# A change to a kernel

A Trainium2 kernel in Tile for eight cores. Each change is traced through the code before it is run; then its result is given, and at the end why.

## The inputs

From the reference program:

~~~python
D_MODEL = 1024
BATCH = 1
SEQ = 4096
DEPTH = 1
CHUNK = 64
GLA_WIDTH = D_MODEL // 2
GLA_HEADS = 4
GLA_DV = GLA_WIDTH // GLA_HEADS
GLA_DK = GLA_DV // 2
GLA_KW = GLA_HEADS * GLA_DK
GLA_LOWRANK = 16
GLA_GATE_NORM = 16.0
HG_WIDTH = D_MODEL // 2
HG_EXPAND = 128
HG_HEADS = HG_WIDTH // HG_EXPAND
HG_DK = HG_EXPAND
HG_DV = HG_WIDTH // HG_HEADS
IN_WIDTHS = [GLA_KW, GLA_KW, GLA_WIDTH, GLA_WIDTH, GLA_LOWRANK,
             HG_WIDTH, HG_WIDTH, HG_WIDTH, HG_WIDTH, 2 * D_MODEL]
IN_TOTAL = int(sum(IN_WIDTHS))
IN_SPLITS = [int(s) for s in np.cumsum(IN_WIDTHS)[:-1]]
EPS = 1e-6
LB_FLOOR = 1e-30
kernel_name = "hybrid_gla_hgrn2_chunk_causal_adaln"
_drawn_inputs = setup_float32
def setup_float32(seed: int = 0) -> dict:
    key = jax.random.key(0)
    ks = jax.random.split(key, 16)
    D = D_MODEL
    nrm = jax.random.normal
    f32 = jnp.float32
    return {
        "x": nrm(ks[0], (BATCH, SEQ, D), f32),
        "c": nrm(ks[1], (BATCH, D), f32),
        "norm_w": 1.0 + 0.02 * nrm(ks[2], (DEPTH, D), f32),
        "ada_w": nrm(ks[3], (DEPTH, D, 3 * D), f32) * D ** -0.5,
        "ada_b": 0.02 * nrm(ks[4], (DEPTH, 3 * D), f32),
        "w_in": nrm(ks[5], (DEPTH, D, IN_TOTAL), f32) * D ** -0.5,
        "gla_wa2": nrm(ks[6], (DEPTH, GLA_LOWRANK, GLA_KW), f32) * GLA_LOWRANK ** -0.5,
        "gla_ba": 0.1 * nrm(ks[7], (DEPTH, GLA_KW), f32),
        "gla_norm_w": 1.0 + 0.02 * nrm(ks[8], (DEPTH, GLA_DV), f32),
        "hgrn_gamma": nrm(ks[9], (DEPTH, HG_WIDTH), f32),
        "hgrn_norm_w": 1.0 + 0.02 * nrm(ks[10], (DEPTH, HG_DV), f32),
        "merge_b": 0.02 * nrm(ks[11], (DEPTH, 2 * D), f32),
        "w_up_gla": nrm(ks[12], (DEPTH, GLA_WIDTH, D), f32) * GLA_WIDTH ** -0.5,
        "w_up_hgrn": nrm(ks[13], (DEPTH, HG_WIDTH, D), f32) * HG_WIDTH ** -0.5,
        "w_out": nrm(ks[14], (DEPTH, D, D), f32) * D ** -0.5,
        "final_norm_w": 1.0 + 0.02 * nrm(ks[15], (D,), f32),
    }
def setup_float32(seed=0):
    import zlib
    import numpy as np
    out = dict(_drawn_inputs(seed))
    spreads = {}
    factors = {'norm_w': 4.44,
     'gla_ba': 2.875,
     'gla_norm_w': 8.0,
     'hgrn_norm_w': 8.0,
     'merge_b': 8.0,
     'final_norm_w': 2.846}
    for name, (base, spread) in spreads.items():
        noise = np.random.default_rng([zlib.crc32(name.encode()), seed]).standard_normal(out[name].shape)
        drawn = base * np.exp(spread * noise) if base else spread * noise
        out[name] = __import__('jax').numpy.asarray(drawn.astype(out[name].dtype))
    for name, factor in factors.items():
        out[name] = (out[name] * factor).astype(out[name].dtype)
    return out
def setup_inputs():
    return {k: jnp.asarray(v).astype(jnp.bfloat16) for k, v in setup_float32(0).items()}
~~~

## The kernel

This version passes the check below.

~~~python
import math
from contextlib import ExitStack
import ml_dtypes
import numpy as np
import concourse.bass as bass
from concourse import mybir
from concourse.kernels.custom_comms.operand import DstId, remote_transfer
from concourse.libnrt import PhysicalAddress, get_dma_mask_from_physical, logical_to_physical_core_id
F32 = mybir.dt.float32
BF16 = mybir.dt.bfloat16
F32R = mybir.dt.float32r
ACT = mybir.ActivationFunctionType
ALU = mybir.AluOpType
ET = mybir.EngineType
P = 128
NB = 4
GROUPS = [list(range(8))]
C_GQ, C_GK, C_GV, C_GZ, C_LR, C_HQ, C_HF, C_HI, C_HZ, C_MG = (
    0, 256, 512, 1024, 1536, 1552, 2064, 2576, 3088, 3600)
LN_SHIFT = 50
def input_shard_spec():
    return {
        "x": (None, ("core_a", "core_b", "hbm"), None),
        "c": (None, ("core_a", "core_b", "hbm")),
        "ada_w": (None, ("core_a", "core_b", "hbm"), None),
    }
def _consts():
    ident = np.eye(P, dtype=np.float32)
    l = np.arange(P)
    tri = ((l[:, None] // 64 == l[None, :] // 64) & (l[:, None] > l[None, :])).astype(np.float32)
    ind = (l[:, None] // 64 == np.arange(2)[None, :]).astype(np.float32)
    ones = np.ones((P, P), np.float32)
    onehot = np.zeros((P, 8, 32), np.float32)
    onehot[:, np.arange(8), np.arange(8) // 4] = 1.0
    return np.concatenate([ident, tri, tri / 16, ones, ind, ind / 16, onehot.reshape(P, 256)],
                          axis=1).astype(ml_dtypes.bfloat16)
def kernel(tc, ins, outs):
    nc = tc.nc
    out = outs[0][:, :, :].flatten_outer_dims()
    ctab = nc.inline_tensor(_consts(), name="ctab")
    before = (np.arange(8)[None, :] < np.arange(8)[:, None]).astype(np.float32)
    ptab = nc.inline_tensor((np.arange(P)[:, None] % 64 == np.arange(P)[None, :] % 64).astype(np.float32), name="ptab")
    mtab = nc.inline_tensor(np.concatenate([before, 1 - before], axis=1), name="mtab")
    w_in = ins["w_in"][0, :, :].rearrange("(t p) c -> p t c", p=P)
    x_dr = ins["x"][0, :, :].rearrange("(b p) d -> p b d", p=P)
    ada = ins["ada_w"][0, :, :]
    def after(inst, dep, sync=False):
        cls = mybir.DependencyClass.Sync if sync else mybir.DependencyClass.NoSync
        tc.add_manual_dep(inst.ins, dep.ins.name,
                          mybir.DependencyInfo(cls, mybir.DependencyReason.DATA), reason="order")
    with ExitStack() as es:
        def pool(name, bufs=1, stack=es, **kw):
            return stack.enter_context(tc.tile_pool(name=name, bufs=bufs, **kw))
        es.enter_context(tc.manual_schedule(engines={ET.PE, ET.Activation, ET.DVE, ET.SP}))
        cst = pool("cst")
        wp = pool("wp", 8)
        dram = pool("dram", space=bass.MemoryType.DRAM)
        es4, es2, es1 = ExitStack(), ExitStack(), ExitStack()
        proj = pool("proj", stack=es4, reuse_waits="tile", side="right")
        st = pool("st", stack=es2, reuse_waits="tile", side="right")
        ps = pool("ps", 8, space=bass.MemoryType.PSUM)
        def bank(dtype=F32, name="bank"):
            return ps.tile([P, 512], dtype, name=name, tag="ps")
        def ctile(shape, dtype, name):
            return cst.tile(shape, dtype, name=name)
        wt = {}
        def wtile(n, cw, rows=8):
            wt[n] = wp.tile([P, rows, cw], BF16, name="w_" + n, tag="w" if cw > 32 else "wlr",
                            bufs=8 if cw > 32 else 1)
            return wt[n]
        def wload(n, cw, src, rows=8):
            return nc.sync.dma_start(out=wtile(n, cw, rows)[:], in_=src)
        es0 = ExitStack()
        early = pool("early", stack=es0)
        xs = ctile([P, NB, 1024], BF16, "xs")
        adaw = early.tile([P, 3072], BF16, name="adaw")
        whf = wtile("hf", 512)
        cT = ctile([P, 1], BF16, "cT")
        ck = ctile([P, 772], BF16, "ck")
        early_p = ctile([32, P], BF16, "early_p")
        nc.scalar.preload_act_table_set("natural_log_exp_and_others")
        nc.scalar.dma_start(out=cT[:], in_=ins["c"][0, :].rearrange("(p o) -> p o", o=1))
        nc.scalar.dma_start(out=early_p[24:32, :], in_=ins["norm_w"][0, :].rearrange("(t p) -> t p", p=P))
        nc.gpsimd.dma_start(out=early_p[0:24, :], in_=ins["ada_b"][0, :].rearrange("(t p) -> t p", p=P))
        nc.sync.dma_start(out=adaw[:, 0:1024], in_=ada[:, 0:1024])
        nc.sync.dma_start(out=xs[:, 0, 0:768], in_=x_dr[:, 0, 0:768])
        nc.sync.dma_start(out=adaw[:, 1024:2048], in_=ada[:, 1024:2048])
        nc.sync.dma_start(out=xs[:, 0, 768:1024], in_=x_dr[:, 0, 768:1024])
        nc.sync.dma_start(out=ck[:, 0:P], in_=ctab[:, 0:P])
        nc.sync.dma_start(out=xs[:, 1, :], in_=x_dr[:, 1, :])
        def load_hf(t, n):
            return nc.sync.dma_start(out=whf[:, t:t + n, :], in_=w_in[:, t:t + n, C_HF:C_HF + 512])
        load_hf(0, 1)
        load_hf(1, 1)
        idle = early.tile([P, 512], BF16, name="idle")
        nc.vector.memset(idle[:], 0.0)
        scratch = bank()
        def keep_warm(n, w=512):
            for _ in range(n):
                nc.tensor.matmul(scratch[:, 0:w], lhsT=idle[:, 0:P], rhs=idle[:, 0:w], start=True, stop=True)
        ident, tri, tri16, ones = (ck[:, i * P:(i + 1) * P] for i in range(4))
        ind, ind16 = ck[:, 512:514], ck[:, 514:516]
        onehot = ck[:, 516:772].rearrange("p (h m) -> p h m", h=8)
        small = ctile([18, P], BF16, "small")
        nc.gpsimd.dma_start(out=small[0:16, :], in_=ins["merge_b"][0, :].rearrange("(t p) -> t p", p=P))
        nc.gpsimd.dma_start(out=small[16:17, :], in_=ins["gla_norm_w"][0:1, :])
        nc.gpsimd.dma_start(out=small[17:18, :], in_=ins["hgrn_norm_w"][0:1, :])
        def const_col(v, name):
            t = ctile([P, 1], F32, name)
            nc.vector.memset(t[:], v)
            return t
        epsb = const_col(1e-6, "epsb")
        oneb = const_col(1.0, "oneb")
        lnb = const_col(1e-30 * 2.0 ** LN_SHIFT, "lnb")
        sclg = const_col(math.log(64 ** -0.5), "sclg")
        sclh = const_col(math.log(128 ** -0.5), "sclh")
        ce = ctile([P, 1], F32, "ce")
        nc.scalar.activation(ce[:], cT[:], ACT.Exp, scale=-1.0)
        nc.vector.tensor_scalar_add(ce[:], ce[:], 1.0)
        nc.vector.reciprocal(ce[:], ce[:])
        cact = ctile([P, 1], BF16, "cact")
        nc.vector.tensor_mul(cact[:], ce[:], cT[:])
        mod_mine = ctile([P, 16], F32, "mod_mine")
        mod_all = ctile([P, 9, 16], F32, "mod_all")
        smT = ctile([P, 50], F32, "smT")
        hnw = ctile([P, 1], F32, "hnw")
        mbh = ctile([P, 16], F32, "mbh")
        payt = ctile([P, 398], F32, "pay")
        ssx = ctile([P, NB, 2], F32, "ssx")
        rx = ctile([P, NB], F32, "rx")
        hT = ctile([P, 8, 512], BF16, "hT")
        modf = ctile([P, 16], F32, "modf")
        s1 = ctile([P, 8], F32, "s1")
        tps = {}
        def square_act(b, i, cs):
            junk = early.tile([P, 1024], BF16, name="junk", bufs=2)
            nc.scalar.activation(junk[:, cs], xs[:, b, cs], ACT.Square, accum_out=ssx[:, b, i:i + 1])
        def square_dve(b, i, cs):
            junk = early.tile([P, 1024], BF16, name="junkv", bufs=2)
            nc.vector.scalar_tensor_tensor(junk[:, cs], xs[:, b, cs], 1.0, xs[:, b, cs], ALU.mult, ALU.mult,
                                           accum_out=ssx[:, b, i:i + 1])
        def mean_eps(b):
            nc.vector.tensor_scalar(ssx[:, b, 0:1], ssx[:, b, 0:1], 1.0 / 1024, 1e-6, ALU.mult, ALU.add)
            return ssx[:, b, 0:1]
        def square_rows(b):
            square_act(b, 1, slice(384, 1024))
            square_dve(b, 0, slice(0, 384))
            return mean_eps(b)
        def mod_cols(pp, c0, n):
            return [nc.tensor.matmul(pp[:, i:i + 1], lhsT=adaw[:, (c0 + i) * P:(c0 + i + 1) * P], rhs=cact[:],
                                     start=True, stop=True) for i in range(n)]
        keep_warm(8)
        mp = bank()
        mod_mm = mod_cols(mp, 0, 8)
        keep_warm(2, 64)
        mod_mm += mod_cols(mp[:, 8:16], 8, 8)
        keep_warm(1, 160)
        square_act(0, 0, slice(0, 768))
        rest = mean_eps(0)
        square_act(0, 1, slice(768, 1024))
        nc.vector.tensor_copy(mod_mine[:], mp[:, 0:16])
        with tc.collective(replica_groups=GROUPS, shared_outs=[mod_all[:, 0:8, :]], sems=1) as cc:
            inc = cc.remote_dma_broadcast_einops(mod_all[:, 0:8, :], mod_mine[:], remote_sem=cc.sems[0],
                                                 repeat="R p f -> S p R f")
            mod_trigger = cc.last_trigger
            cc.wait_inc(cc.sems[0], inc, acquire=[mod_all[:, 0:8, :]])
        sp = bank(BF16)
        nc.tensor.transpose(sp[:, 0:32], early_p[:], ident[0:32, 0:32])
        nc.vector.tensor_copy(smT[:, 0:32], sp[:, 0:32])
        nc.vector.tensor_copy(mod_all[:, 8, :], sp[:, 0:16])
        after(load_hf(2, 1), mod_mm[8], sync=True)
        load_hf(3, 1)
        load_hf(4, 2)
        nc.sync.dma_start(out=xs[:, 2, :], in_=x_dr[:, 2, :])
        load_hf(6, 2)
        nc.sync.dma_start(out=xs[:, 3, :], in_=x_dr[:, 3, :])
        wlr = wtile("lr", 32)
        nc.gpsimd.memset(wlr[:, :, 16:32], 0.0)
        nc.sync.dma_start(out=wlr[:, :, 0:16], in_=w_in[:, :, C_LR:C_LR + 16])
        wload("gk", 256, w_in[:, :, C_GK:C_GK + 256])
        nc.sync.dma_start(out=adaw[:, 2048:3072], in_=ada[:, 2048:3072])
        wa2 = ctile([P, 256], BF16, "wa2")
        nc.gpsimd.memset(wa2[:], 0.0)
        for j in range(4):
            after(nc.gpsimd.dma_start(out=wa2[32 * j:32 * j + 16, :], in_=ins["gla_wa2"][0, :, :]), mod_trigger)
        after(nc.gpsimd.dma_start(out=wa2[112:113, :], in_=ins["gla_ba"][0:1, :]), mod_trigger)
        pairs = ctile([P, P], F32, "pairs")
        after(nc.gpsimd.dma_start(out=pairs[:], in_=ptab[:, :]), mod_trigger)
        nc.sync.dma_start(out=ck[:, P:772], in_=ctab[:, P:772])
        for n, c0, cw in [("gv", C_GV, 512), ("hi", C_HI, 512)]:
            wload(n, cw, w_in[:, :, c0:c0 + cw])
        pid = nc.sync.partition_id()
        maskt = ctile([P, 16], F32, "maskt")
        nc.sync.dma_start(
            out=maskt[:], in_=mtab[bass.ds(pid, 1), :].partition_broadcast(P).rearrange("p a b -> p (a b)"))
        for n, c0, cw in [("gq", C_GQ, 256), ("hq", C_HQ, 512), ("gz", C_GZ, 512), ("hz", C_HZ, 512)] + [
                ("mg%d" % i, C_MG + 512 * i, 512) for i in range(4)]:
            wload(n, cw, w_in[:, :, c0:c0 + cw])
        for n, k in (("ug", "w_up_gla"), ("uh", "w_up_hgrn")):
            wload(n, 1024, ins[k][0, :, :].rearrange("(t p) c -> p t c", p=P), rows=4)
        wo_dr = ins["w_out"][0, :, :].rearrange("(t p) c -> p t c", p=P)
        for i in range(2):
            wload("o%d" % i, 512, wo_dr[:, :, i * 512:(i + 1) * 512])
        fnw = ctile([P, 1024], BF16, "fnw")
        nc.sync.dma_start(out=fnw[:], in_=ins["final_norm_w"][:].partition_broadcast(P))
        def rstd_rows(b, rest):
            r = rx[:, b:b + 1]
            nc.scalar.activation(r, ssx[:, b, 1:2], ACT.Ln, scale=1.0 / 1024, bias=rest)
            nc.scalar.activation(r, r, ACT.Exp, scale=-0.5)
        diags = {}
        def diag_rows(b):
            diags[b] = early.tile([P, P], BF16, name="diag", bufs=2)
            nc.vector.tensor_scalar_mul(diags[b][:], ident, rx[:, b:b + 1])
        ACT_T = (2, 5, 6, 7)
        DVE_T = (0, 1, 3, 4)
        def where(b, t):
            return tps[b][1][:, ACT_T.index(t), :] if t in ACT_T else tps[b][0][:, DVE_T.index(t), :]
        def transpose_rows(b):
            tps[b] = [ps.tile([P, 4, P], F32, name="tps", tag="ps") for _ in range(2)]
            for t in range(8):
                nc.tensor.matmul(where(b, t), lhsT=xs[:, b, t * P:(t + 1) * P], rhs=diags[b][:],
                                 start=True, stop=True)
        def modulate(b, ts=range(8)):
            cols = slice(b * P, (b + 1) * P)
            for t in ts:
                src = where(b, t)
                if t in ACT_T:
                    nc.scalar.activation(hT[:, t, cols], src, ACT.Identity, scale=s1[:, t:t + 1],
                                         bias=modf[:, t:t + 1])
                else:
                    nc.vector.tensor_scalar(hT[:, t, cols], src, s1[:, t:t + 1], modf[:, t:t + 1],
                                            ALU.mult, ALU.add)
        rstd_rows(0, rest)
        diag_rows(0)
        keep_warm(2)
        keep_warm(1, 128)
        transpose_rows(0)
        keep_warm(1)
        square_act(1, 1, slice(0, 1024))
        nc.vector.tensor_reduce(modf[:], mod_all[:].rearrange("p r f -> p f r"), mybir.AxisListType.X, ALU.add)
        nc.vector.scalar_tensor_tensor(s1[:], modf[:, 8:16], 1.0, smT[:, 24:32], ALU.add, ALU.mult)
        rstd_rows(1, epsb[:])
        modulate(0, range(4))
        diag_rows(1)
        modulate(0, range(4, 8))
        sfp = pool("sfp", stack=es1, side="right", reuse_waits="tile")
        sf = [sfp.tile([P, 512], F32, name="sf%d" % b, bufs=1) for b in range(NB)]
        hf_ps = {}
        def hf(b, ts):
            if b not in hf_ps:
                hf_ps[b] = bank()
            for t in ts:
                nc.tensor.matmul(hf_ps[b][:], lhsT=hT[:, t, b * P:(b + 1) * P], rhs=whf[:, t, :],
                                 start=(t == 0), stop=(t == 7))
        def forget(b):
            nc.scalar.activation(sf[b][:], hf_ps[b][:], ACT.Sigmoid)
        hf(0, range(4))
        transpose_rows(1)
        hf(0, range(4, 6))
        modulate(1, range(4))
        rest = square_rows(2)
        modulate(1, range(4, 6))
        rstd_rows(2, rest)
        diag_rows(2)
        modulate(1, range(6, 8))
        hf(1, range(4))
        hf(0, range(6, 8))
        hf(1, range(4, 6))
        transpose_rows(2)
        rest = square_rows(3)
        modulate(2, range(5))
        rstd_rows(3, rest)
        diag_rows(3)
        modulate(2, range(5, 8))
        hf(1, range(6, 8))
        hf(2, range(4))
        transpose_rows(3)
        modulate(3)
        nc.scalar.preload_act_table_set("sigmoid_and_others")
        hf(2, range(4, 8))
        hf(3, range(8))
        for b in range(4):
            forget(b)
        nc.scalar.preload_act_table_set("natural_log_exp_and_others")
        gp = bank()
        mod_cols(gp, 16, 8)
        sp2 = bank(BF16)
        nc.tensor.transpose(sp2[:, 0:18], small[:], ident[0:18, 0:18])
        nc.vector.tensor_copy(smT[:, 32:50], sp2[:, 0:18])
        nc.vector.tensor_copy(payt[:, 390:398], gp[:, 0:8])
        nc.vector.tensor_scalar_mul(hnw[:], smT[:, 49:50], -1.0)
        biasrow = ctile([P, 1], F32, "biasrow")
        nc.vector.tensor_copy(biasrow[:], ident[:, 112:113])
        nc.vector.tensor_scalar_mul(mbh[:], smT[:, 32:48], 0.5)
        es0.close()
        def proj_nat(b, n, c0, cw):
            pp = bank()
            for t in range(8):
                nc.tensor.matmul(pp[:, 0:cw], lhsT=hT[:, t, b * P:(b + 1) * P], rhs=wt[n][:, t, c0:c0 + cw],
                                 start=(t == 0), stop=(t == 7))
            return pp
        def proj_T(n, c0, m):
            pp = bank()
            for t in range(8):
                nc.tensor.matmul(pp[0:m, :], lhsT=wt[n][:, t, c0:c0 + m], rhs=hT[:, t, :],
                                 start=(t == 0), stop=(t == 7))
            return pp
        ph = pool("ph", 2, stack=es1, reuse_waits="tile")
        sring = pool("sring", 3, stack=es1, reuse_waits="tile")
        lh = [ph.tile([P, 512], BF16, name="lh%d" % b, bufs=1) for b in range(NB)]
        lg = [ph.tile([P, 512], BF16, name="lg%d" % b, bufs=1) for b in range(2)]
        zs = proj.tile([P, 8, 512], BF16, name="zs")
        qx = proj.tile([P, 6, 512], BF16, name="qx")
        Sbf = proj.tile([P, 8, 6, P], BF16, name="Sbf")
        pay = payt[:, 0:384].bitcast(BF16)
        decay = ctile([P, 8, 6], F32, "decay")
        cumG = ctile([P, 8, 6], F32, "cumG")
        ecum = ctile([P, 8, 6], F32, "ecum")
        glr = st.tile([P, 512], BF16, name="glr")
        kraw = ph.tile([P, NB, 256], BF16, name="kraw", bufs=1)
        def lnf(b):
            lf32 = ph.tile([P, 512], F32, name="lf32")
            nc.scalar.activation(lf32[:], sf[b][:], ACT.Ln, scale=2.0 ** LN_SHIFT, bias=lnb[:])
            nc.vector.tensor_scalar_add(lh[b][:], lf32[:], -LN_SHIFT * math.log(2.0))
        def ypair(g):
            yp = bank()
            for i in range(2):
                b = 2 * g + i
                nc.tensor.matmul(yp[:, i * 256:(i + 1) * 256], lhsT=glr[:, b * P:(b + 1) * P], rhs=wa2[:],
                                 start=True, stop=True)
            ya = ph.tile([P, 512], F32, name="ya")
            nc.scalar.activation(ya[:], yp[:], ACT.Abs)
            nc.scalar.activation(ya[:], ya[:], ACT.Exp, scale=-1.0)
            nc.scalar.activation(ya[:], ya[:], ACT.Ln, bias=oneb[:])
            nc.vector.scalar_tensor_tensor(lg[g][:], yp[:], 0.0, ya[:], ALU.min, ALU.subtract)
        state, vbuf = {}, {}
        def decays(b):
            lgb = lg[b // 2][:, (b % 2) * 256:(b % 2) * 256 + 256]
            gh = bank()
            nc.tensor.matmul(gh[:], lhsT=tri, rhs=lh[b][:], start=True, stop=True)
            gg = bank()
            nc.tensor.matmul(gg[:, 0:256], lhsT=tri16, rhs=lgb, start=True, stop=True)
            for h in range(4):
                nc.tensor.matmul(gg[:, 256 + 2 * h:258 + 2 * h], lhsT=lh[b][:, h * P:(h + 1) * P], rhs=ind,
                                 start=True, stop=True)
            for h in range(2):
                nc.tensor.matmul(gg[:, 264 + 2 * h:266 + 2 * h], lhsT=lgb[:, h * P:(h + 1) * P], rhs=ind16,
                                 start=True, stop=True)
            eh = ph.tile([P, 512], F32, name="eh")
            nc.scalar.activation(eh[:], gh[:], ACT.Exp, bias=sclh[:])
            eg = ph.tile([P, 256], F32, name="eg")
            nc.scalar.activation(eg[:], gg[:, 0:256], ACT.Exp, bias=sclg[:])
            gend = gg[:, 256:268].rearrange("p (h c) -> p c h", c=2)
            nc.scalar.activation(decay[:, 2 * b:2 * b + 2, :], gend, ACT.Exp)
            kh = ph.tile([P, 512], BF16, name="kh")
            nc.vector.scalar_tensor_tensor(kh[:], sf[b][:], 1.0, eh[:], ALU.subtract, ALU.mult)
            kg = ph.tile([P, 256], BF16, name="kg")
            nc.vector.tensor_mul(kg[:], kraw[:, b, :], eg[:])
            for c in range(2):
                n = 2 * b + c
                if n == 0:
                    nc.vector.tensor_copy(cumG[:, 0, :], gend[:, 0, :])
                else:
                    nc.vector.tensor_add(cumG[:, n, :], cumG[:, n - 1, :], gend[:, c, :])
            state[b] = dict(kh=kh, kg=kg)
        def keys(g):
            pk = bank()
            for i in range(2):
                b = 2 * g + i
                for t in range(8):
                    nc.tensor.matmul(pk[:, i * 256:(i + 1) * 256], lhsT=hT[:, t, b * P:(b + 1) * P],
                                     rhs=wt["gk"][:, t, :], start=(t == 0), stop=(t == 7))
            nc.vector.tensor_copy(kraw[:, 2 * g:2 * g + 2, :], pk[:].rearrange("p (a k) -> p a k", a=2))
        def vals(b, n, dst):
            pv = proj_nat(b, n, 0, 512)
            v = ph.tile([P, 512], BF16, name=dst)
            nc.scalar.copy(v[:], pv[:])
            vbuf[b, dst] = v
        def chunk_states(b):
            kh, kg, gv, hv = state[b]["kh"], state[b]["kg"], vbuf[b, "gv"], vbuf[b, "hv"]
            dh, dg = [bank(), bank()], [bank(), bank()]
            for h in range(4):
                for q0 in (0, 64):
                    for c in range(2):
                        r = slice(64 * c, 64 * c + 64)
                        nc.tensor.matmul(dh[c][q0:q0 + 64, h * P:(h + 1) * P],
                                         lhsT=kh[r, h * P + q0:h * P + q0 + 64], rhs=hv[r, h * P:(h + 1) * P],
                                         start=True, stop=True, tile_position=(64 * c, q0))
            for g in range(4):
                q0 = 64 * (g % 2)
                for c in range(2):
                    r = slice(64 * c, 64 * c + 64)
                    nc.tensor.matmul(dg[c][q0:q0 + 64, (g // 2) * P:(g // 2 + 1) * P],
                                     lhsT=kg[r, g * 64:(g + 1) * 64], rhs=gv[r, g * P:(g + 1) * P],
                                     start=True, stop=True, tile_position=(64 * c, q0))
            for c in range(2):
                n = 2 * b + c
                last = n == 7
                S = None if last else sring.tile([P, 6, P], F32, name="S")
                for j in range(6):
                    d = dh[c][:, j * P:(j + 1) * P] if j < 4 else dg[c][:, (j - 4) * P:(j - 3) * P]
                    dst = pay[:, j * P:(j + 1) * P] if last else S[:, j, :]
                    if n == 0:
                        nc.vector.tensor_copy(dst, d)
                    else:
                        nc.vector.scalar_tensor_tensor(dst, state["S"][:, j, :], decay[:, n, j:j + 1], d,
                                                       ALU.mult, ALU.add)
                if not last:
                    nc.gpsimd.tensor_copy(Sbf[:, n, :, :], S[:])
                state["S"] = S
        plr = bank()
        for t in range(8):
            j = t // 2
            nc.tensor.matmul(plr[32 * j:32 * j + 32, :], lhsT=wt["lr"][:, t, :], rhs=hT[:, t, :],
                             start=(t % 2 == 0), stop=(t % 2 == 1), tile_position=(0, 32 * j))
        nc.vector.tensor_scalar_add(glr[:], plr[:], biasrow[:])
        lnf(0)
        keys(0)
        ypair(0)
        lnf(1)
        keys(1)
        lnf(2)
        lnf(3)
        ypair(1)
        vals(0, "gv", "gv")
        decays(0)
        vals(0, "hi", "hv")
        decays(1)
        for b in range(1, NB):
            vals(b, "gv", "gv")
            chunk_states(b - 1)
            vals(b, "hi", "hv")
            if b < NB - 1:
                decays(b + 1)
        nc.scalar.activation(ecum[:], cumG[:], ACT.Exp)
        nc.vector.tensor_copy(payt[:, 384:390], ecum[:, 7, :])
        nc.scalar.preload_act_table_set("silu_and_others")
        def queries(i):
            pq = proj_T("gq" if i < 2 else "hq", (i if i < 2 else i - 2) * P, P)
            if i < 2:
                nc.scalar.copy(qx[:, i, :], pq[:])
            else:
                nc.scalar.activation(qx[:, i, :], pq[:], ACT.Silu)
        queries(0)
        chunk_states(3)
        es1.close()
        rec = st.tile([P, 8, 398], F32, name="rec")
        with tc.collective(replica_groups=GROUPS, shared_outs=[rec[:]], sems=1) as cc:
            inc = cc.remote_dma_broadcast_einops(rec[:], payt[:], remote_sem=cc.sems[0], repeat="R p f -> S p R f")
            cc.wait_inc(cc.sems[0], inc, acquire=[rec[:]])
        apr = st.tile([P, 7, 6], F32, name="apr")
        wgt = st.tile([P, 7, 6], F32, name="wgt")
        S0 = st.tile([P, 6, P], F32, name="S0")
        gpool = pool("gpool", reuse_waits="tile")
        es3 = ExitStack()
        mid = pool("mid", stack=es3, reuse_waits="tile")
        gates = gpool.tile([P, 16, 512], BF16, name="gates")
        og = ctile([P, 8, 512], BF16, "og")
        def out_gates(i):
            pz = proj_T("gz" if i < 4 else "hz", (i % 4) * P, P)
            nc.scalar.activation(zs[:, i, :], pz[:], ACT.Silu)
        for i in range(1, 6):
            queries(i)
        for i in range(8):
            out_gates(i)
        ghalf = ctile([P, 8], F32, "ghalf")
        nc.vector.tensor_reduce(ghalf[:], rec[:, :, 390:398].rearrange("p r f -> p f r"), mybir.AxisListType.X, ALU.add)
        nc.vector.tensor_add(ghalf[:], ghalf[:], smT[:, 16:24])
        nc.vector.tensor_scalar_mul(ghalf[:], ghalf[:], 0.5)
        grow_dr = dram.tile([1, 1024], F32, name="grow_dr")
        grow = ctile([P, 1024], BF16, "grow")
        nc.gpsimd.dma_start(out=grow_dr[0, :].rearrange("(t p) -> p t", p=P), in_=ghalf[:])
        nc.gpsimd.dma_start(out=grow[:], in_=grow_dr[0:1, :].partition_broadcast(P).rearrange("p a b -> p (a b)"))
        lower = maskt[:, 0:7].unsqueeze(2).broadcast_to([P, 7, 6])
        upper = maskt[:, 8:15].unsqueeze(2).broadcast_to([P, 7, 6])
        nc.vector.tensor_mul(apr[:], rec[:, 0:7, 384:390], lower)
        nc.vector.tensor_add(apr[:], apr[:], upper)
        nc.vector.memset(wgt[:, 6, :], 1.0)
        for i in range(5, -1, -1):
            nc.vector.tensor_mul(wgt[:, i, :], wgt[:, i + 1, :], apr[:, i + 1, :])
        nc.vector.tensor_mul(wgt[:], wgt[:], lower)
        for i in range(7):
            for j in (4, 5, 0, 1):
                src = rec[:, i, j * 64:(j + 1) * 64].bitcast(BF16)
                dst = S0[:, j, :]
                if i == 0:
                    nc.vector.tensor_scalar_mul(dst, src, wgt[:, i, j:j + 1])
                else:
                    nc.vector.scalar_tensor_tensor(dst, src, wgt[:, i, j:j + 1], S0[:, j, :], ALU.mult, ALU.add)
            term = st.tile([P, 2, P], F32, name="term", bufs=2)
            acc = S0[:, 2:4, :]
            nc.gpsimd.tensor_mul(acc if i == 0 else term[:], rec[:, i, 128:256].bitcast(BF16).rearrange(
                "p (a v) -> p a v", a=2), wgt[:, i, 2:4].unsqueeze(2).broadcast_to([P, 2, P]))
            if i:
                nc.gpsimd.tensor_add(acc, acc, term[:])
        def local_state(n, j):
            return pay[:, j * P:(j + 1) * P] if n == 7 else Sbf[:, n, j, :]
        for j in (4, 5, 0, 1):
            for n in range(8):
                nc.vector.scalar_tensor_tensor(Sbf[:, n, j, :], S0[:, j, :], ecum[:, n, j:j + 1], local_state(n, j),
                                               ALU.mult, ALU.add)
        for j in (2, 3):
            carried = st.tile([P, 8, P], F32, name="carried")
            nc.gpsimd.tensor_mul(carried[:], S0[:, j:j + 1, :].broadcast_to([P, 8, P]),
                                 ecum[:, :, j:j + 1].broadcast_to([P, 8, P]))
            nc.gpsimd.tensor_add(Sbf[:, 0:7, j, :], carried[:, 0:7, :], Sbf[:, 0:7, j, :])
            folded = nc.gpsimd.tensor_add(Sbf[:, 7, j, :], carried[:, 7, :], local_state(7, j))
        for i in range(2):
            for t in range(8):
                after(nc.gpsimd.tensor_mul(wt["o%d" % i][:, t, :], wt["o%d" % i][:, t, :],
                                           grow[:, i * 512:(i + 1) * 512]), folded)
        def merge_gate(i):
            pm = bank()
            for t in range(8):
                nc.tensor.matmul(pm[:, 0:384], lhsT=wt["mg%d" % (i // 4)][:, t, (i % 4) * P:(i % 4) * P + P],
                                 rhs=hT[:, t, 0:384], start=(t == 0), stop=(t == 7))
            return lambda: nc.scalar.activation(gates[:, i, 0:384], pm[:, 0:384], ACT.Tanh, scale=0.5,
                                                bias=mbh[:, i:i + 1])
        def merge_gates_tail(i0, n):
            pm = bank()
            for k in range(n):
                i = i0 + k
                for t in range(8):
                    nc.tensor.matmul(pm[:, k * P:(k + 1) * P],
                                     lhsT=wt["mg%d" % (i // 4)][:, t, (i % 4) * P:(i % 4) * P + P],
                                     rhs=hT[:, t, 384:512], start=(t == 0), stop=(t == 7))
            for k in range(n):
                i = i0 + k
                nc.scalar.activation(gates[:, i, 384:512], pm[:, k * P:(k + 1) * P], ACT.Tanh, scale=0.5,
                                     bias=mbh[:, i:i + 1])
        sqs = [mid.tile([P, 512], BF16, name="sq%d" % h) for h in range(8)]
        def read_out(heads):
            po = {h: bank() for h in heads}
            def rows(h):
                return slice(64 * (h % 2), 64 * (h % 2) + 64) if h < 4 else slice(0, P)
            def pos(h):
                return dict(tile_position=(64 * (h % 2), 0)) if h < 4 else {}
            def src(h):
                return (h // 2, 4 + h // 2) if h < 4 else (h - 2, h - 4)
            for n in range(8):
                cs = slice(64 * n, 64 * n + 64)
                for h in heads:
                    i, j = src(h)
                    nc.tensor.matmul(po[h][:, cs], lhsT=Sbf[rows(h), n, j, :], rhs=qx[rows(h), i, cs],
                                     start=True, stop=True, **pos(h))
            for h in heads:
                nc.scalar.activation(sqs[h][:], po[h][:], ACT.Square)
                nc.vector.scalar_tensor_tensor(og[:, h, :], po[h][:], smT[:, 48:49] if h < 4 else hnw[:],
                                               zs[:, h, :], ALU.mult, ALU.mult)
        mg = iter(range(16))
        def fill(n):
            for _ in range(n):
                merge_gate(next(mg))()
        fill(1)
        read_out((0, 1))
        read_out((2, 3))
        fill(2)
        for h in range(4, 8):
            read_out((h,))
            if h < 7:
                fill(1)
        late_gate = merge_gate(next(mg))
        pn = bank()
        for h in range(8):
            nc.tensor.matmul(pn[32 * (h % 4):32 * (h % 4) + 32, :], lhsT=onehot[:, h, :], rhs=sqs[h][:],
                             start=(h < 4), stop=(h > 3), tile_position=(0, 32 * (h % 4)))
        rsb = mid.tile([P, 512], BF16, name="rsb")
        rbc = mid.tile([P, 8, 512], BF16, name="rbc")
        rs_dr = dram.tile([8, 512], BF16, name="rs_dr")
        nc.scalar.preload_act_table_set("abs_reciprocal_sqrt_and_small")
        nc.scalar.activation(rsb[:], pn[:], ACT.Abs_reciprocal_sqrt, scale=1.0 / P, bias=epsb[:])
        nc.scalar.preload_act_table_set("silu_and_others")
        late_gate()
        for g in range(4):
            nc.sync.dma_start(out=rs_dr[2 * g:2 * g + 2, :], in_=rsb[32 * g:32 * g + 2, :])
        for g in range(4):
            nc.sync.dma_start(out=rbc[:, 2 * g:2 * g + 2, :], in_=rs_dr[2 * g:2 * g + 2, :].partition_broadcast(P))
        fill(9)
        for h in (0, 4, 1, 5, 2, 6, 3, 7):
            nc.vector.tensor_mul(og[:, h, :], og[:, h, :], rbc[:, 2 * (h % 4) + h // 4, :])
        es3.close()
        es2.close()
        es4.close()
        fin = pool("fin", 2, reuse_waits="tile")
        land = pool("land", 1, reuse_waits="tile", side="right")
        arrived = [land.tile([P, 7, 1024], BF16, name="arrived%d" % b) for b in range(NB)]
        sent = [fin.tile([P, 1024], BF16, name="yo%d" % b, bufs=1) for b in range(NB)]
        x3 = fin.tile([P, 2, 512], BF16, name="x3", bufs=1)
        fnw3 = fin.tile([P, 512], BF16, name="fnw3", bufs=1)
        for h in range(2):
            cols = slice(512 * h, 512 * h + 512)
            nc.sync.dma_start(out=x3[64 * h:64 * h + 64, :, :],
                              in_=ins["x"][0, 384:512, cols].rearrange("(a p) d -> p a d", p=64))
            nc.sync.dma_start(out=fnw3[64 * h:64 * h + 64, :], in_=ins["final_norm_w"][cols].partition_broadcast(64))
        def up_merge(r0, n, mT=None, parts=(0, 4), between=None):
            rows = slice(r0, r0 + n)
            mT = mT or fin.tile([P, 8, n], BF16, name="mT%d" % n)
            for d in parts:
                up = [bank()[:, 0:4 * n] for _ in range(2)]
                for side in range(2):
                    for i in range(4):
                        for v in range(4):
                            nc.tensor.matmul(up[side][:, i * n:(i + 1) * n],
                                             lhsT=wt["ug" if side == 0 else "uh"][:, v, (d + i) * P:(d + i + 1) * P],
                                             rhs=og[:, side * 4 + v, rows], start=(v == 0), stop=(v == 3))
                        if between and side == 0 and i == 0:
                            between()
                part = []
                for side in range(2):
                    t = fin.tile([P, 4, n], BF16, name="t%d_%d" % (side, n))
                    nc.vector.scalar_tensor_tensor(t[:], gates[:, 8 * side + d:8 * side + d + 4, rows], 1.0,
                                                   up[side].rearrange("p (a r) -> p a r", a=4), ALU.add, ALU.mult)
                    part.append(t)
                nc.vector.tensor_add(mT[:, d:d + 4, :], part[0][:], part[1][:])
            return mT
        def rstd(dst, total):
            nc.scalar.activation(dst[:], total, ACT.Abs_reciprocal_sqrt, scale=1.0 / 1024, bias=epsb[:])
        def out_proj(b, mT):
            y = fin.tile([P, 1024], F32, name="y", bufs=1)
            ss = fin.tile([P, 2], F32, name="ss")
            po = [bank(), bank()]
            for t4 in (0, 4):
                for half in range(2):
                    for t in range(t4, t4 + 4):
                        nc.tensor.matmul(po[half][:], lhsT=mT[:, t, :], rhs=wt["o%d" % half][:, t, :],
                                         start=(t == 0), stop=(t == 7))
            for half in range(2):
                cs = slice(half * 512, half * 512 + 512)
                nc.vector.tensor_add(y[:, cs], po[half][:], xs[:, b, cs])
                junk2 = fin.tile([P, 512], BF16, name="junk2")
                nc.scalar.activation(junk2[:], y[:, cs], ACT.Square, accum_out=ss[:, half:half + 1])
            r = fin.tile([P, 1], F32, name="r")
            nc.vector.tensor_add(r[:], ss[:, 0:1], ss[:, 1:2])
            rstd(r, r[:])
            nc.vector.scalar_tensor_tensor(sent[b][:], y[:], r[:], fnw[:], ALU.mult, ALU.mult)
        def half_cols(po, mT, ts, cs, first):
            for t in ts:
                for h in range(2):
                    nc.tensor.matmul(po[64 * h:64 * h + 64, 0:cs.stop - cs.start], lhsT=mT[:, t, :],
                                     rhs=wt["o%d" % h][:, t, cs], start=(first and t == 0), stop=(t == 7),
                                     tile_position=(0, 64 * h))
        def add_x(po, a, cs):
            for h in range(2):
                nc.tensor.matmul(po[64 * h:64 * h + 64, 0:cs.stop - cs.start], lhsT=ident[:, 64 * h:64 * h + 64],
                                 rhs=x3[:, a, cs], start=True, stop=False, tile_position=(0, 64 * h))
        def tables(name):
            nc.scalar.preload_act_table_set(name)
        for b in range(3):
            mT = up_merge(b * P, P)
            merge_gates_tail(3 * b, 3 if b < 2 else 2)
            tables("abs_reciprocal_sqrt_and_small")
            out_proj(b, mT)
            tables("silu_and_others")
        merge_gates_tail(8, 4)
        merge_gates_tail(12, 4)
        tables("abs_reciprocal_sqrt_and_small")
        m0 = up_merge(384, 64)
        ylast = fin.tile([P, 1024], F32, name="y", bufs=1)
        ya, yb = ylast[:, 0:512], ylast[:, 512:1024]
        ss3 = fin.tile([P, 4], F32, name="ss3", bufs=1)
        yw = fin.tile([P, 512], BF16, name="yw", bufs=1)
        jlast = fin.tile([P, 512], BF16, name="junk2")
        def out_half(po, mT, cols, first, done):
            for i, cs in enumerate(cols):
                half_cols(po[i], mT, range(4), cs, first)
            for i, cs in enumerate(cols):
                half_cols(po[i], mT, range(4, 8), cs, False)
                done(i, po[i][:, 0:cs.stop - cs.start], cs)
        acols = [slice(0, 320), slice(320, 512)]
        bcols = [slice(0, 320), slice(320, 512)]
        def done_a(i, src, cs):
            nc.vector.tensor_add(yb[:, cs], src, x3[:, 0, cs])
            nc.scalar.activation(jlast[:, cs], yb[:, cs], ACT.Square, accum_out=ss3[:, i:i + 1])
            if i == 1:
                for cs in acols:
                    nc.vector.tensor_mul(ya[:, cs], yb[:, cs], fnw3[:, cs])
                nc.vector.tensor_add(ss3[:, 1:2], ss3[:, 0:1], ss3[:, 1:2])
        def done_b(i, src, cs):
            nc.scalar.activation(jlast[:, cs], src, ACT.Square, accum_out=ss3[:, 2 + i:3 + i])
            nc.vector.tensor_mul(yw[:, cs], src, fnw3[:, cs])
        out_half([bank(), bank()], m0, acols, True, done_a)
        pb = [bank() for _ in bcols]
        for i, cs in enumerate(bcols):
            add_x(pb[i], 1, cs)
        def pair_sums(cols):
            tot = bank()
            for c in cols:
                nc.tensor.matmul(tot[:, 0:1], lhsT=pairs[:].bitcast(F32R), rhs=ss3[:, c:c + 1].bitcast(F32R),
                                 start=(c == cols[0]), stop=(c == cols[-1]))
            return tot
        def scale_a():
            tot = pair_sums((1,))
            r = fin.tile([P, 1], F32, name="r")
            rstd(r, tot[:, 0:1])
            nc.scalar.activation(sent[3][:, acols[0]], ya[:, acols[0]], ACT.Copy, scale=r[:])
            nc.vector.tensor_scalar_mul(sent[3][:, acols[1]], ya[:, acols[1]], r[:])
        m1 = up_merge(448, 64, parts=(0,))
        up_merge(448, 64, m1, parts=(4,), between=scale_a)
        out_half(pb, m1, bcols, False, done_b)
        tot = pair_sums((2, 3))
        r = fin.tile([P, 1], F32, name="r")
        rstd(r, tot[:, 0:1])
        nc.vector.tensor_scalar_mul(sent[3][:, 512:1024], yw[:], r[:])
        whole = slice(0, 1024)
        units = [(b, [(slice(0, P), whole, b * P, whole)],
                  [(slice(n * i, n * i + n), whole, b * P + n * i, whole) for i in range(P // n)])
                 for b, n in ((0, 128), (1, 128), (2, 64))]
        cuts = [((0, 32), (32, 64), (64, 96), (96, 128)), ((0, 32), (32, 64), (64, 96), (96, 112), (112, 128))]
        for a in range(2):
            cols, r0 = slice(512 * a, 512 * a + 512), 3 * P + 64 * a
            halves = [slice(512 * h, 512 * h + 512) for h in range(2)]
            units.append((3, [(slice(64 * h, 64 * h + 64), cols, r0, halves[h]) for h in range(2)],
                          [(slice(p0, p1), cols, r0 + p0 % 64, halves[p0 // 64]) for p0, p1 in cuts[a]]))
        out_v = out.rearrange("(r s) d -> s r d", r=8)
        with tc.collective(replica_groups=GROUPS, shared_outs=[t[:] for t in arrived], sems=sum(len(u[2]) for u in units)) as cc:
            for arm in tc.SwitchCoreId([ET.Pool, ET.SP], n=256):
                rank = arm.logical % 8
                cores = [logical_to_physical_core_id(arm.logical - rank + r, arm.node_id_4 & 1, trn_type="TRN2")
                         for r in range(8)]
                masks = [get_dma_mask_from_physical(c, cores[0]) for c in cores]
                root = PhysicalAddress.from_phys(cores[0])
                if rank == 0:
                    cc.wait_entry_barrier(synchronizes=[t[:] for t in arrived])
                sem = iter(cc.sems)
                for b, own, pieces in units:
                    if rank == 0:
                        for pp, cols, r0, oc in own:
                            eng = nc.gpsimd if b == 3 else nc.sync
                            eng.dma_start(out=out_v[r0:r0 + pp.stop - pp.start, 0, oc], in_=sent[b][pp, cols])
                    for pp, cols, r0, oc in pieces:
                        recv = next(sem)
                        if rank:
                            cc.remote_dma_fused([remote_transfer(
                                dst_ids=[DstId(rid=root.rid, pnc=root.pnc)], dma_engine_mask=masks[rank],
                                remote_sem=recv.sem, src=sent[b][pp, cols], dst=arrived[b][pp, rank - 1, cols])])
                        else:
                            cc.wait_inc(recv, sum(m.bit_count() for m in masks[1:]), acquire=[arrived[b][pp, :, cols]])
                            nc.sync.dma_start(out=out_v[r0:r0 + pp.stop - pp.start, 1:8, oc],
                                              in_=arrived[b][pp, :, cols])
~~~

## The check

Each version is built for the chip and then run in the instruction-level simulator with its race detector on. The run must end, and the outputs must be finite and agree with the reference within bounds. A version can fail by a data race, a semaphore race, a deadlock, NaN or inf, wrong values, a read of memory that it has not written, or a refusal by the build. The simulator fills memory that was never written with NaN and refuses most reads of bytes that still belong to an earlier tile. Tile gives a tile its slot at its first write; tiles of one tag take their slots in the order in which the code first writes them, while other ready work may be reordered; a deadlock over slots is found when the kernel is built. The race detector takes semaphore waits and drains, with what follows from them, as order. Queue order serves between TensorE's matmuls and transposes, except in the row-tile case below; on another engine it does not order a compute instruction's write after an earlier compute instruction's read, whatever the distance. It also counts as data races, when nothing orders them, two engines on one PSUM bank and 32-partition quadrant, reads included; two matmuls from different row tiles of one tiling mode into one bank and quadrant; and two Pool instructions in which different Q7 cores both read or both write the same 16 partitions, the cores being counted from each operand's start partition. A wait on an engine's compute instruction covers its earlier compute instructions. Most reads of SBUF or PSUM bytes last written under another tensor's name are refused, padding included.

## Change 1, to the kernel above

~~~diff
--- before.py
+++ after.py
@@ -352,9 +352,9 @@
             nc.scalar.activation(eg[:], gg[:, 0:256], ACT.Exp, bias=sclg[:])
             gend = gg[:, 256:268].rearrange("p (h c) -> p c h", c=2)
             nc.scalar.activation(decay[:, 2 * b:2 * b + 2, :], gend, ACT.Exp)
-            kh = ph.tile([P, 512], BF16, name="kh")
+            kh = ph.tile([P, 512], BF16, name="kh", bufs=3)
             nc.vector.scalar_tensor_tensor(kh[:], sf[b][:], 1.0, eh[:], ALU.subtract, ALU.mult)
-            kg = ph.tile([P, 256], BF16, name="kg")
+            kg = ph.tile([P, 256], BF16, name="kg", bufs=3)
             nc.vector.tensor_mul(kg[:], kraw[:, b, :], eg[:])
             for c in range(2):
                 n = 2 * b + c
@@ -373,12 +373,13 @@
             nc.vector.tensor_copy(kraw[:, 2 * g:2 * g + 2, :], pk[:].rearrange("p (a k) -> p a k", a=2))
         def vals(b, n, dst):
             pv = proj_nat(b, n, 0, 512)
-            v = ph.tile([P, 512], BF16, name=dst)
+            v = ph.tile([P, 512], BF16, name=dst, bufs=3)
             nc.scalar.copy(v[:], pv[:])
             vbuf[b, dst] = v
-        def chunk_states(b):
+        def state_updates(b):
             kh, kg, gv, hv = state[b]["kh"], state[b]["kg"], vbuf[b, "gv"], vbuf[b, "hv"]
-            dh, dg = [bank(), bank()], [bank(), bank()]
+            dh, both = [bank(), bank()], bank()
+            dg = [both[:, 0:256], both[:, 256:512]]
             for h in range(4):
                 for q0 in (0, 64):
                     for c in range(2):
@@ -393,6 +394,8 @@
                     nc.tensor.matmul(dg[c][q0:q0 + 64, (g // 2) * P:(g // 2 + 1) * P],
                                      lhsT=kg[r, g * 64:(g + 1) * 64], rhs=gv[r, g * P:(g + 1) * P],
                                      start=True, stop=True, tile_position=(64 * c, q0))
+            return dh, dg
+        def chunk_states(b, dh, dg):
             for c in range(2):
                 n = 2 * b + c
                 last = n == 7
@@ -426,12 +429,16 @@
         decays(0)
         vals(0, "hi", "hv")
         decays(1)
-        for b in range(1, NB):
-            vals(b, "gv", "gv")
-            chunk_states(b - 1)
-            vals(b, "hi", "hv")
-            if b < NB - 1:
-                decays(b + 1)
+        vals(1, "gv", "gv")
+        vals(1, "hi", "hv")
+        decays(2)
+        vals(2, "gv", "gv")
+        for b, d in [(b, state_updates(b)) for b in range(2)]:
+            chunk_states(b, *d)
+        vals(2, "hi", "hv")
+        decays(3)
+        vals(3, "gv", "gv")
+        vals(3, "hi", "hv")
         nc.scalar.activation(ecum[:], cumG[:], ACT.Exp)
         nc.vector.tensor_copy(payt[:, 384:390], ecum[:, 7, :])
         nc.scalar.preload_act_table_set("silu_and_others")
@@ -442,7 +449,8 @@
             else:
                 nc.scalar.activation(qx[:, i, :], pq[:], ACT.Silu)
         queries(0)
-        chunk_states(3)
+        for b, d in [(b, state_updates(b)) for b in (2, 3)]:
+            chunk_states(b, *d)
         es1.close()
         rec = st.tile([P, 8, 398], F32, name="rec")
         with tc.collective(replica_groups=GROUPS, shared_outs=[rec[:]], sems=1) as cc:
@@ -591,7 +599,8 @@
             cols = slice(512 * h, 512 * h + 512)
             nc.sync.dma_start(out=x3[64 * h:64 * h + 64, :, :],
                               in_=ins["x"][0, 384:512, cols].rearrange("(a p) d -> p a d", p=64))
-            nc.sync.dma_start(out=fnw3[64 * h:64 * h + 64, :], in_=ins["final_norm_w"][cols].partition_broadcast(64))
+        nc.gpsimd.tensor_copy(fnw3[0:64, :], fnw[0:64, 0:512])
+        nc.sync.dma_start(out=fnw3[64:P, :], in_=ins["final_norm_w"][512:1024].partition_broadcast(64))
         def up_merge(r0, n, mT=None, parts=(0, 4), between=None):
             rows = slice(r0, r0 + n)
             mT = mT or fin.tile([P, 8, n], BF16, name="mT%d" % n)
@@ -705,7 +714,7 @@
         units = [(b, [(slice(0, P), whole, b * P, whole)],
                   [(slice(n * i, n * i + n), whole, b * P + n * i, whole) for i in range(P // n)])
                  for b, n in ((0, 128), (1, 128), (2, 64))]
-        cuts = [((0, 32), (32, 64), (64, 96), (96, 128)), ((0, 32), (32, 64), (64, 96), (96, 112), (112, 128))]
+        cuts = [((0, 16), (16, 40), (40, 64), (64, 96), (96, 128))] * 2
         for a in range(2):
             cols, r0 = slice(512 * a, 512 * a + 512), 3 * P + 64 * a
             halves = [slice(512 * h, 512 * h + 512) for h in range(2)]
~~~

### Trace

1. The diff, hunk by hunk.
- `decays`: tags `kh` ([128,512] bf16) and `kg` ([128,256] bf16) in pool `ph` go from 2 slots to 3.
- `vals`: tags `gv` and `hv` ([128,512] bf16) go from 2 slots to 3.
- `chunk_states` is split. `state_updates(b)` issues the matmuls and takes three `ps` tiles instead of four: `dh[0]`, `dh[1]` and `both`, with `dg[0] = both[:, 0:256]` and `dg[1] = both[:, 256:512]`. `chunk_states(b, dh, dg)` keeps the VectorE recurrence.
- Schedule: `vals` and `decays` run further ahead; the matmuls of blocks 0 and 1 are issued before either recurrence.
- Blocks 2 and 3 are handled the same way after `queries(0)`.
- `fnw3`: partitions 0..63 come from a GpSimd copy of `fnw[0:64, 0:512]`, partitions 64..127 from one DMA.
- `cuts`: five pieces for each of the two last units; this alters the `sems=` count and the partition ranges of the remote transfers.

2. The shared tile `both`. `bank()` returns `ps.tile([P, 512], dtype, ...)`; 512 fp32 values are 2 KiB per partition, one PSUM bank. Before the change `dg[0]` and `dg[1]` were two live tiles in two banks. Now both are column ranges of one bank. The writer is

`nc.tensor.matmul(dg[c][q0:q0 + 64, (g // 2) * P:(g // 2 + 1) * P], lhsT=kg[r, ...], rhs=gv[r, ...], start=True, stop=True, tile_position=(64 * c, q0))`

with `r = slice(64 * c, 64 * c + 64)` and `c` the innermost loop. By hand:
- g=0, c=0: q0=0, row tile 0, output partitions 0..63, columns 0..127 of `both`.
- g=0, c=1: q0=0, row tile 64, output partitions 0..63, columns 256..383 of `both`.
- g=1, c=0 and c=1: q0=64, partitions 64..127, columns 0..127 from row tile 0 and 256..383 from row tile 64.
- g=3, c=0 and c=1 (last): partitions 64..127, columns 128..255 and 384..511.

Every matmul here is 64 rows by 64 columns, so all share one tiling mode. For each g, the consecutive pair c=0, c=1 comes from row tiles 0 and 64 and writes the same two quadrants of the same bank.

3. Does anything order such a pair? Both instructions are on TensorE, back to back. The columns are disjoint, so neither depends on the other's bytes. Their inputs `kg` and `gv` are written once each, by `tensor_mul(kg[:], ...)` and `nc.scalar.copy(v[:], pv[:])`, before the first of the pair, so no input wait falls between the two. No `after(..., sync=True)` touches these matmuls. Tile gives two TensorE instructions queue order only, and the check excludes queue order across row tiles. The Trainium skill, "PSUM — Partial Sum Buffer", states that different row tiles may not access one bank at the same time, that software has to synchronise them, and that a different address within the same bank and quadrant still collides. The pair g=0, c=0 and c=1 of `state_updates(0)` is therefore a bank conflict of the kind the race detector counts, and it exists on every schedule.

4. The `dh` matmuls beside them. `dh[c]` is a separate tile per `c`, so row tile 0 writes only `dh[0]` and row tile 64 only `dh[1]`. The two values of `q0` are column tiles on different quadrants. These stay clear of step 3's rule.

5. Written-bits in `both`. Every matmul has `start=True, stop=True`; a later start clears bits but leaves data, and nothing accumulates. All four column ranges on both partition halves are written: g=0,1 cover columns 0..127 and 256..383, g=2,3 cover 128..255 and 384..511. The reader `dg[c][:, (j - 4) * P:(j - 3) * P]` for j=4,5 covers exactly 0..255 of each half, so no unwritten bytes are read.

6. Could PSUM slots deadlock at build, ahead of the run? Tag `ps` has 8 slots. The comprehension `[(b, state_updates(b)) for b in range(2)]` holds 3+3 = 6 tiles before the first recurrence read. Earlier tiles at that point: `gh`, `gg` of `decays(2)` and `pv` of `vals(2, "gv")`. Their readers (`eh`, `eg`, `decay`, `cumG`, the copy into `v`) are all issued before the recurrence on ScalarE and VectorE and need nothing from it. Six fit in eight. For blocks 2 and 3 the earlier tile is `pq` of `queries(0)`, released by `nc.scalar.copy(qx[:, i, :], pq[:])`. Again six plus one at most; no cycle forms.

7. SBUF slots in `ph`, three per tag.
- `kh`, `kg`: blocks 0, 1, 2 are written before `state_updates(0)`, filling three slots. Block 3 is written in `decays(3)`, after the matmuls of block 0 that release slot 0.
- `gv`: blocks 0, 1, 2 before the updates, block 3 after them.
- `hv`: blocks 0, 1 before; 2 takes the third slot; 3 takes block 0's slot, whose readers were issued earlier on TensorE.
- `eh`, `eg` keep 2 slots; their readers sit inside the same `decays` call.

Each wait points back to instructions earlier in every queue. The growth is 1024 + 512 + 1024 + 1024 = 3584 bytes per partition; the total of the live pools is not formed here, so a space refusal stays a small open risk.

8. Recurrence order. `chunk_states` runs n = 0,1 | 2,3 | 4,5 | 6,7, in order, with `state["S"]` carried along. `decay[:, n, :]` for n ≤ 3 is written by `decays(0)` and `decays(1)`, for n ≥ 4 by `decays(2)` and `decays(3)`, all issued before use. `cumG[:, 7, :]` is written in `decays(3)` before `activation(ecum[:], cumG[:], ACT.Exp)`. `state[b]` and `vbuf[b, ...]` exist at each call. The values match the old order.

9. `fnw3`. `fnw` holds `final_norm_w` on all partitions, loaded by the earlier `dma_start(out=fnw[:], ...)`; columns 0..511 are what h=0 loaded before. Source and destination are SBUF, bf16, both starting at partition 0, which GpSimd may access. Its Pool neighbours are the `tensor_mul` on `wt["o%d"]` and `grow`, other tensors, also counted from partition 0. The DMA covers partitions 64..127 with elements 512..1023. Together the two writes cover the tile under its own name.

10. `cuts`. The pieces (0,16), (16,40), (40,64), (64,96), (96,128) tile 0..127 without overlap and none crosses 64. Rows `r0 + p0 % 64` are offsets 0, 16, 40 in `halves[0]` and 0, 32 in `halves[1]`, with lengths 16, 24, 24, 32, 32, which fill 64 rows per half. Semaphores: 1+1+2+5+5 = 14 against 13 before, sized by `sum(len(u[2]) for u in units)`, one per piece. How `remote_transfer` treats 24 partitions starting at 16 or 40 lies in lines that are not printed, and the Trainium skill does not say. These transfers come at the kernel's end.

11. Weighing. Step 3 is certain on every schedule and is met in the first `state_updates`, well before the `fnw3` copy and the final collective. Slots close in steps 6 and 7, values in 5 and 8. A build refusal over space or over the new cuts would come earlier, but no printed line shows one. The forecast is a data race: two row tiles writing one bank and quadrant of `both`.

Verdict before the run: it fails with a data race (chance of passing: 3 in 100).

### Result

The version failed with a data race.

~~~text
concourse.bass_interp.WorkerRaceCondition: Worker process crashed during simulation: 1 (exit code 1), 2 (exit code 1), 3 (exit code 1), 4 (exit code 1), 5 (exit code 1), 6 (exit code 1), 7 (exit code 1), 8 (exit code 1)
Worker 1 raised bass_rust.PsumBankConflict: PSUM bank conflict (core 0): PE WRITE(bank_654) and the earlier PE WRITE(bank_654) both use PSUM bank 6, partitions 0-31, and nothing orders them: the earlier instruction is PE instruction #460 and engine PE is only synchronized with PE instructions through #378. PSUM collision: two Tensor Engine matmuls from different row tiles (stationary operands at SBUF partitions 0 and 64, tiling mode 64x64) write the same PSUM bank quadrant (partitions 0-63 and 0-63) without ordering. The PE array runs different row tiles of one tiling mode concurrently; on trn [cut]
Prior Instruction I-671 :  PE Matmult wait:S[Activation_88]>=53 out=[dt.float32@bank_654_set:[[512, 64], [1, 128]]] in=[dt.bfloat16@gv_543_set:[[512, 64], [1, 128]], dt.bfloat16@kg_562_set:[[256, 64], [1, 64]]] start_tensor_calc=True stop_tensor_calc=True tile_size=(64, 64) tile_position=(0, 0) ldweights=False  layer=timed_kernel
Current Instruction I-672 :  PE Matmult out=[dt.float32@bank_654_set+256:[[512, 64], [1, 128]]] in=[dt.bfloat16@gv_543_set+32768:[[512, 64], [1, 128]], dt.bfloat16@kg_562_set+16384:[[256, 64], [1, 64]]] start_tensor_calc=True stop_tensor_calc=True tile_size=(64, 64) tile_position=(64, 0) ldweights=False  layer=timed_kernel
Prior Instruction Traceback:
File "kernel.py", line 436, in kernel
for b, d in [(b, state_updates(b)) for b in range(2)]:
File "kernel.py", line 394, in state_updates
nc.tensor.matmul(dg[c][q0:q0 + 64, (g // 2) * P:(g // 2 + 1) * P],
~~~

## Trying a fix

Step 3 found this fault. Instructions I-671 and I-672 are its g=0 pair, c=0 and c=1, at tile positions (0, 0) and (64, 0); `bank_654` is `both`, and `+256` is `dg[1]`. Each row tile needs its own bank, as `dh` already gives.

~~~diff
--- before.py
+++ after.py
@@ -379,6 +379,5 @@
         def state_updates(b):
             kh, kg, gv, hv = state[b]["kh"], state[b]["kg"], vbuf[b, "gv"], vbuf[b, "hv"]
-            dh, both = [bank(), bank()], bank()
-            dg = [both[:, 0:256], both[:, 256:512]]
+            dh, dg = [bank(), bank()], [bank(), bank()]
             for h in range(4):
                 for q0 in (0, 64):
~~~

Row tile 0 now writes only `dh[0]` and `dg[0]`, row tile 64 only `dh[1]` and `dg[1]`. Two blocks hold 4+4 = 8 tiles, exactly the eight `ps` slots. Every earlier tile is released by readers issued before the recurrence, so no cycle should form. The 24-partition remote pieces and the Pool copy into `fnw3` were not reached by the failing run and remain the larger risk. Chance of passing: 77 in 100.

The patched version was refused by the build.

~~~text
[INTERNAL_ERROR] [NCC_INLA001] Unhandled exception with message: === BIR verification failed ===
Reason: Instruction output is consumed by FP32r matmult I-2134 but is not rounded to FP32r
Instruction: I-2067
Opcode: Activation
Instruction Source: (Activation: I-2067)Source Kernel "test_kernel:timed_kernel"File "kernel.py",line 681
~~~

### A second try, on top of the first

The message names no PSUM conflict, but a build refusal cannot confirm that the race is gone; by the code, it is closed. Counted back from `units`, line 681 is the `done_a` activation with `accum_out=ss3[:, i:i + 1]`, I-2067. I-2134 is a matmul of `pair_sums`, the only place that reads with `bitcast(F32R)`. `ss3` is an F32 tile, so its sums are written as plain fp32; `done_b` and the `tensor_add` write it likewise. No line of the change touches these, and the message does not tell why the unchanged lines passed before. The repair must make operand and producer types agree. Reading both operands as F32 in the one matmul serves every producer and both calls, without requiring rounding of the sums.

~~~diff
--- before.py
+++ after.py
@@ -694,5 +694,5 @@
             tot = bank()
             for c in cols:
-                nc.tensor.matmul(tot[:, 0:1], lhsT=pairs[:].bitcast(F32R), rhs=ss3[:, c:c + 1].bitcast(F32R),
+                nc.tensor.matmul(tot[:, 0:1], lhsT=pairs[:], rhs=ss3[:, c:c + 1],
                                  start=(c == cols[0]), stop=(c == cols[-1]))
             return tot
~~~

No matmul reads FP32r any more, so the named rule has nothing left to refuse. `pairs` and `ss3` are both F32, and the sums keep at least their precision, with the same tiles, banks and start flags. Still untested by a finished run are the 8-of-8 PSUM slots, the Pool write into `fnw3` and the 24-partition remote pieces; the last is the main doubt. Chance of passing: 70 in 100.

The patched version passed the check.

The pass confirms that separate `dg` banks and F32 reads in `pair_sums` satisfy build and simulator together; the patched version was not run on a chip. Both cure: no bank takes two row tiles unordered, and no matmul needs FP32r-rounded sums. The packing into three banks per block and the FP32r matmuls are given up. Unproven is why the original kernel's same `bitcast(F32R)` line was accepted.

## Why change 1 failed

The deciding rule, that different row tiles of one tiling mode must not write one bank quadrant unordered, is in the check, the message and the Trainium skill, "PSUM — Partial Sum Buffer". Before the change, `dh, dg = [bank(), bank()], [bank(), bank()]` gave each `c` its own bank; there queue order suffices.

The second rule is the build's, as the message puts it for the Activation I-2067: an output that an FP32r matmul consumes must be rounded to FP32r.

A chip would be harmed by the first fault: that skill page reports error 1004 for such writes at four or more fp32 columns per matmul, and these write 128 (not run on a chip).

The trace in hindsight. Steps 2 and 3 decided the race. Step 2 holds: "64 rows by 64 columns" is the array tile, and each output is 64 partitions by 128 columns, as the step lists.

Step 7 left the SBUF total unformed, and step 10 rested on unprinted `remote_transfer` lines. The failing version was built and reached simulation, which settles the space doubt and shows that the slots of steps 6 and 7 do not deadlock. The count "six plus one at most" in step 6 is too low: `gg` of `decays(3)` may still be unread beside `pq` while blocks 2 and 3 fill their tiles. Its readers also come earlier in program order, so the conclusion that no cycle forms holds. The patched version holds eight PSUM tiles for each pair of blocks where step 6 counted six, and it passed. It keeps `bufs=3`, the `fnw3` copy and the new `cuts`, so they pass in the simulator; on a chip they are not run.

The trace named no second fault. The build's refusal over FP32r came at a line the change had not touched, which the trace did not examine.

To carry over. When PSUM outputs are packed into one bank to save slots, list the `tile_position` row of every matmul that writes it. Outputs from different row tiles of one tiling mode on the same quadrants need separate banks, or a wait or an explicit drain that orders them, even at disjoint columns.
